# A change to a kernel

A Trainium2 kernel in Tile. Each change is traced through the code before it is run; then its result is given, and at the end why.

## The inputs

From the reference program:

~~~python
D_MODEL = 1024
BATCH = 1
SEQ = 1024
DEPTH = 2
HEAD_DIM = 64
A_HEADS = 4
A_QK_DIM = HEAD_DIM // 2
B_HEADS = 6
B_PATTERNS = ((128, 1), (512, 4), (2048, 16))
C_HEADS = 6
C_KV_HEADS = 2
C_HALF_WINDOW = 128
C_BLOCK = 128
Q_BLOCK = 128
N_ATTN_HEADS = A_HEADS + B_HEADS + C_HEADS
FFN_HIDDEN = -(-(8 * D_MODEL) // (3 * 256)) * 256
LN_EPS = 1e-5
NEG = -1e30
A_Q = A_HEADS * 2 * A_QK_DIM
A_K = A_HEADS * 2 * A_QK_DIM
A_V = A_HEADS * HEAD_DIM
B_Q = B_HEADS * HEAD_DIM
B_K = B_HEADS * HEAD_DIM
B_V = B_HEADS * HEAD_DIM
C_Q = C_HEADS * HEAD_DIM
C_K = C_KV_HEADS * HEAD_DIM
C_V = C_KV_HEADS * HEAD_DIM
IN_SPLITS = (A_Q, A_K, A_V, B_Q, B_K, B_V, C_Q, C_K, C_V)
IN_WIDTH = A_Q + A_K + A_V + B_Q + B_K + B_V + C_Q + C_K + C_V
VALUE_SLOTS = (2, 5, 8)
kernel_name = "hybrid_diff_dilated_swa_deepnorm_encoder"
_drawn_inputs = setup_inputs
def setup_inputs(seed: int = 0) -> dict:
    key = jax.random.key(seed)
    ks = jax.random.split(key, 13)
    beta = (8 * DEPTH) ** -0.25
    f32 = jnp.float32
    x = jax.random.normal(ks[0], (BATCH, SEQ, D_MODEL), f32)
    c = jax.random.normal(ks[1], (BATCH, D_MODEL), f32)
    w_ada = jax.random.normal(ks[2], (DEPTH, D_MODEL, 6 * D_MODEL), f32) * (0.1 * D_MODEL ** -0.5)
    b_ada = 0.02 * jax.random.normal(ks[3], (DEPTH, 6 * D_MODEL), f32)
    col_scale = np.ones((IN_WIDTH,), np.float32)
    off = 0
    for i, w in enumerate(IN_SPLITS):
        if i in VALUE_SLOTS:
            col_scale[off:off + w] = beta
        off += w
    w_in = jax.random.normal(ks[4], (DEPTH, D_MODEL, IN_WIDTH), f32) * (D_MODEL ** -0.5) * jnp.asarray(col_scale)
    lam = 0.1 * jax.random.normal(ks[5], (DEPTH, 4, A_QK_DIM), f32)
    subln_g = 1.0 + 0.02 * jax.random.normal(ks[6], (DEPTH, HEAD_DIM), f32)
    sink = 0.5 * jax.random.normal(ks[7], (DEPTH, C_HEADS), f32)
    w_out = jax.random.normal(ks[8], (DEPTH, D_MODEL, D_MODEL), f32) * (D_MODEL ** -0.5) * beta
    ln_g = 1.0 + 0.02 * jax.random.normal(ks[9], (DEPTH, 2, D_MODEL), f32)
    ln_b = 0.02 * jax.random.normal(ks[10], (DEPTH, 2, D_MODEL), f32)
    w_gu = jax.random.normal(ks[11], (DEPTH, D_MODEL, 2 * FFN_HIDDEN), f32) * (D_MODEL ** -0.5) * beta
    w_down = jax.random.normal(ks[12], (DEPTH, FFN_HIDDEN, D_MODEL), f32) * (FFN_HIDDEN ** -0.5) * beta
    return {"x": x, "c": c, "w_ada": w_ada, "b_ada": b_ada, "w_in": w_in, "lam": lam,
            "subln_g": subln_g, "sink": sink, "w_out": w_out, "ln_g": ln_g, "ln_b": ln_b,
            "w_gu": w_gu, "w_down": w_down}
def setup_inputs(seed=0):
    import zlib
    import numpy as np
    out = dict(_drawn_inputs(seed))
    spreads = {}
    factors = {'b_ada': 2.805, 'subln_g': 8.0, 'sink': 28.276}
    for name, (base, spread) in spreads.items():
        noise = np.random.default_rng([zlib.crc32(name.encode()), seed]).standard_normal(out[name].shape)
        drawn = base * np.exp(spread * noise) if base else spread * noise
        out[name] = __import__('jax').numpy.asarray(drawn.astype(out[name].dtype))
    for name, factor in factors.items():
        out[name] = (out[name] * factor).astype(out[name].dtype)
    return out
~~~

## The kernel

This version passes the check below. Parts that the changes do not touch are left out, as marked.

~~~python
import math
from contextlib import ExitStack
import numpy as np
import concourse.bass as bass
import concourse.tile as tile
from concourse import mybir
F32 = mybir.dt.float32
F32R = mybir.dt.float32r
F16 = mybir.dt.float16
BF16 = mybir.dt.bfloat16
I32 = mybir.dt.int32
AF = mybir.ActivationFunctionType
ALU = mybir.AluOpType
PSUM = bass.MemoryType.PSUM
DRAM = bass.MemoryType.DRAM
T = 1024
D = 1024
P = 128
NCH = 8
FH = 2816
NF = FH // P
DEPTH = 2
EPS = 1e-5
ALPHA = (2 * DEPTH) ** 0.25
BIG = 1e30
SLOPES = [float(np.float32(2.0 ** (-8.0 * i / 16))) for i in range(1, 17)]
SL_C = SLOPES[:6]
SL_A = SLOPES[6:10]
SL_B = SLOPES[10:]
C_ID, C_QS, C_BLK, C_D, C_DC = 0, 128, 136, 138, 138 + 1920
# ... lines 31 to 33 left out
C_ALL = C_I2 + 512
def const_table():
# ... lines 36 to 57 left out
    return t
def span(half):
    return half if isinstance(half, slice) else slice(half * 512, half * 512 + 512)
def parts(a, half):
    return a[half] if isinstance(a, dict) else (a[0][:, span(half)], a[1][:, span(half)])
def run_steps(gen, n=100):
    for _ in range(n):
        if next(gen, gen) is gen:
            return
def paced(gen, marks):
    n = 0
    for m in marks:
        while n < m:
            n += 1
            yield
        next(gen, None)
    for _ in gen:
        yield
class Trunk:
    def __init__(self, ctx, tc, x, c, w_ada, b_ada, w_in, lam, subln_g, sink, w_out, ln_g, ln_b, w_gu, w_down, ct, out):
        self.tc, self.nc = tc, tc.nc
        self.x, self.c, self.w_ada, self.b_ada, self.w_in = x, c, w_ada, b_ada, w_in
        self.lam, self.subln_g, self.sink, self.w_out = lam, subln_g, sink, w_out
        self.ln_g, self.ln_b, self.w_gu, self.w_down, self.ct, self.out = ln_g, ln_b, w_gu, w_down, ct, out
        pool = lambda n, **k: ctx.enter_context(tc.tile_pool(name=n, bufs=1, **k))
# ... lines 83 to 85 left out
        self.ps = pool("ps", space=PSUM)
# ... lines 87 to 89 left out
    BUFS = dict(H=16, O=16, E=3, raw=3, wh=2, wl=2, ST=4, BE=8, tab=1, V1=1, V2=2, bias=2, kc=2, HR=2, HW=16, TA=2, MM=2)
    def t(self, tag, shape=(P, 1024), dt=F32):
        self.n += 1
        if tag in ("S", "AV"):
            return self.psr.tile(list(shape), dt, tag=tag, name=f"{tag}_{self.n}", bufs=self.banks[tag])
        if tag in ("X", "WG", "TG", "MA", "MR", "EX"):
            return self.xr.tile(list(shape), dt, tag=tag, name=f"{tag}_{self.n}", bufs=self.xbufs[tag])
        pool = self.ps if tag in ("TA", "MM") else self.reg if tag in ("H", "BE", "tab", "V1", "V2", "bias", "kc", "HR", "HW") else self.sb
        return pool.tile(list(shape), dt, tag=tag, name=f"{tag}_{self.n}", bufs=self.BUFS[tag])
    def region(self):
        if self.reg is not None:
            self.reg.release()
        self.n += 1
        self.reg = self.tc.alloc_tile_pool(name=f"reg{self.n}", bufs=1, side="right", reuse_waits="tile")
    def xregion(self, **bufs):
        if self.xr is not None:
            self.xr.release()
        self.n += 1
        self.xbufs = bufs
        self.xr = self.tc.alloc_tile_pool(name=f"xr{self.n}", bufs=1, reuse_waits="tile")
    def psum(self, **banks):
        if self.psr is not None:
            self.psr.release()
        self.n += 1
        self.banks = banks
        self.psr = self.tc.alloc_tile_pool(name=f"psr{self.n}", bufs=1, space=PSUM, reuse_waits="tile")
    def small(self, shape, tag, bufs=2, dt=F32):
        self.n += 1
        return self.sb.tile(list(shape), dt, tag=tag, name=f"{tag}_{self.n}", bufs=bufs)
    def const(self, shape, name, dt=F32):
        return self.cp.tile(list(shape), dt, tag=name, name=name)
    def split(self, hi, lo, src):
        self.nc.scalar.copy(hi, src)
        self.nc.vector.tensor_tensor(out=lo, in0=src, in1=hi.bitcast(F32), op=ALU.subtract)
    def setup(self):
        nc = self.nc
        self.ident = self.const([P, P], "ident")
        nc.sync.dma_start(self.ident, self.ct[:, C_ID:C_ID + P])
        crow = self.t("E", (NCH, P))
        nc.sync.dma_start(crow, self.c.rearrange("o (k p) -> (o k) p", p=P))
        ps = self.t("MM", (P, 512))
        nc.tensor.transpose(ps[:, :NCH], crow, self.ident[:NCH, :NCH])
        self.csil = self.const([P, NCH], "csil")
        nc.scalar.activation(self.csil, ps[:, :NCH], AF.Silu)
        self.mean1 = self.const([P, 1], "mean1")
        nc.vector.memset(self.mean1, 1.0 / D)
        self.zero = self.const([1, 64], "zero", BF16)
        nc.vector.memset(self.zero, 0.0)
        self.ones = self.const([P, 1], "ones")
        nc.vector.memset(self.ones, 1.0)
        self.vec, self.der, self.lamneg, self.sinkb, self.subg = [], [], [], [], []
    def setup_vec(self, l):
        nc = self.nc
        rows = self.t("E", (80, P))
        nc.sync.dma_start(rows[0:48], self.b_ada[l].rearrange("(j p) -> j p", p=P))
        nc.sync.dma_start(rows[48:64], self.ln_g[l].rearrange("i (k p) -> (i k) p", p=P))
        nc.sync.dma_start(rows[64:80], self.ln_b[l].rearrange("i (k p) -> (i k) p", p=P))
        ps = self.t("MM", (P, 512))
        nc.tensor.transpose(ps[:, :80], rows, self.ident[:80, :80])
        v = self.const([P, 80], f"vec{l}")
        nc.vector.tensor_copy(v, ps[:, :80])
        self.vec.append(v)
        self.der.append(self.const([P, 48], f"der{l}"))
    def setup_heads(self, l):
        nc = self.nc
        if l == 0:
            self.qs = self.const([P, 8], "qs")
            nc.sync.dma_start(self.qs, self.ct[:, C_QS:C_QS + 8])
            self.blk = self.const([P, 2], "blk")
            nc.sync.dma_start(self.blk, self.ct[:, C_BLK:C_BLK + 2])
        linit = 0.8 - 0.6 * math.exp(-0.3 * l)
        g0 = self.const([P, 1], f"subg{l}")
        col = self.subln_g[l].rearrange("(p o) -> p o", o=1)
        nc.sync.dma_start(g0[:64], col)
        nc.sync.dma_start(g0[64:], col)
        g1 = self.const([P, 1], f"subgs{l}")
        nc.vector.tensor_scalar(out=g1, in0=g0, scalar1=1.0 - linit, scalar2=None, op0=ALU.mult)
        self.subg.append(g1)
        sk = self.const([P, 6], f"sink{l}")
        nc.sync.dma_start(sk, self.sink[l:l + 1, :].to_broadcast([P, 6]))
        self.sinkb.append(sk)
        lm = self.t("E", (P, 128))
        nc.sync.dma_start(lm, self.lam[l:l + 1].rearrange("o a b -> o (a b)").to_broadcast([P, 128]))
        lmv = lm.rearrange("p (a b c) -> p a b c", a=2, b=2)
        pr = self.t("E", (P, 2, 32))
        nc.vector.tensor_tensor(out=pr, in0=lmv[:, :, 0], in1=lmv[:, :, 1], op=ALU.mult)
        dot = self.small([P, 2], "lamd", 1)
        nc.vector.tensor_reduce(out=dot, in_=pr, axis=mybir.AxisListType.X, op=ALU.add)
        ex = self.small([P, 2], "lame", 1)
        nc.scalar.activation(ex, dot, AF.Exp)
        ln = self.const([P, 1], f"lamneg{l}")
        nc.vector.scalar_tensor_tensor(out=ln, in0=ex[:, 1:2], scalar=-linit, in1=ex[:, 0:1], op0=ALU.add, op1=ALU.subtract)
        self.lamneg.append(ln)
    def mod_steps(self, l):
        for l, c in [(l, c) for c in (40, 44)] + [(l + 1, c) for c in range(0, 48, 4)]:
            yield from self.mod_rows(l, c, 4, "MA", "MR")
            yield
            self.mod_finish()
    def mod_block(self, l, c, n, tag, between=None, raws=None):
        for k in self.mod_rows(l, c, n, tag, raws):
            if between is not None:
                between(k)
    def mod_rows(self, l, c, n, tag, raws=None):
        nc = self.nc
        acc = self.t(tag, (P, n * P))
        for k in range(NCH):
# ... lines 196 to 203 left out
            yield k
    def mod_finish(self):
        for a in self.pending:
            self.mod_columns(*a)
        self.pending = []
    def mod_columns(self, l, c, n, acc):
        nc = self.nc
        ps = self.t("MM", (P, 512))
# ... lines 212 to 217 left out
        else:
            nc.vector.scalar_tensor_tensor(out=d, in0=ps[:, :n], scalar=1.0, in1=v, op0=ALU.add, op1=ALU.add)
            if c // 8 in (2, 5):
                nc.vector.tensor_scalar(out=d, in0=d, scalar1=1.0 / ALPHA, scalar2=None, op0=ALU.mult)
    def load_w(self, src, kt, parts=None):
        nc = self.nc
        wh, wl = parts or (self.t("wh", dt=F32R), self.t("wl", dt=F32R))
        for k in range(0, kt, 4):
            n = min(4, kt - k)
            raw = self.t("raw", (P, 512))
            nc.sync.dma_start(raw[:, :n * P].rearrange("p (k m) -> p k m", m=P), src[k * P:(k + n) * P].rearrange("(k p) m -> p k m", p=P))
            with self.tc.high_priority():
                self.split(wh[:, k * P:(k + n) * P], wl[:, k * P:(k + n) * P], raw[:, :n * P])
        return [a[:, :kt * P].rearrange("p (k m) -> p k m", m=P) for a in (wh, wl)]
    def proj(self, ps, w, a, half, order=None):
        for _ in self.proj_steps(ps, w, a, half, order):
            pass
    def proj_steps(self, ps, w, a, half, order=None):
        nc = self.nc
        wh, wl = w
        order = order or range(len(a))
        for k in order:
            ah, al = parts(a[k], half)
            nc.tensor.matmul(ps, wh[:, k], ah, start=k == order[0], stop=False)
            yield
            nc.tensor.matmul(ps, wh[:, k], al, start=False, stop=False)
            yield
            nc.tensor.matmul(ps, wl[:, k], ah, start=False, stop=k == order[-1])
            yield
    def rsqrt(self, v, w):
        nc = self.nc
        y = self.small([P, w], "rsy", 2)
        nc.vector.tensor_scalar(out=y.bitcast(I32), in0=v.bitcast(I32), scalar1=-0.5, scalar2=1597463007.0, op0=ALU.mult, op1=ALU.add)
        for _ in range(3):
            a = self.small([P, w], "rsa", 2)
            nc.vector.tensor_tensor(out=a, in0=y, in1=y, op=ALU.mult)
            nc.vector.scalar_tensor_tensor(out=a, in0=a, scalar=-0.5, in1=v, op0=ALU.mult, op1=ALU.mult)
            z = self.small([P, w], "rsy", 2)
            nc.vector.scalar_tensor_tensor(out=z, in0=a, scalar=1.5, in1=y, op0=ALU.add, op1=ALU.mult)
            y = z
        return y
    def halves(self, tag, w=512):
        while True:
            if tag == "E":
                t = self.t("E")
                yield t[:, :w]
                yield t[:, 512:512 + w]
            else:
                yield self.t(tag, (P, w))
    def modulate(self, X, H, l, b, half, tiles, k):
        d = self.der[l]
        sl = span(half)
        h = next(tiles)
        self.nc.gpsimd.tensor_scalar(out=h, in0=X[k][:, sl], scalar1=d[:, (b + 1) * 8 + k:(b + 1) * 8 + k + 1],
                                     scalar2=d[:, b * 8 + k:b * 8 + k + 1], op0=ALU.mult, op1=ALU.add)
        self.split(*parts(H[k], half), h)
    def add_sum(self, acc, X, d, half):
        sl = span(half)
        if d == 1:
            acc.append(self.t("ST", (P, sl.stop - sl.start)))
            self.nc.gpsimd.tensor_tensor(out=acc[0], in0=X[0][:, sl], in1=X[1][:, sl], op=ALU.add)
        elif d > 1:
            self.nc.gpsimd.tensor_tensor(out=acc[0], in0=acc[0], in1=X[d][:, sl], op=ALU.add)
    def norm(self, X, l, i, half, acc, tag="ST", mod=None, fine=False):
        nc = self.nc
        sl = span(half)
# ... lines 284 to 289 left out
        sums, tiles = [], self.halves(tag, w)
# ... lines 291 to 302 left out
        for b in range(nb):
            for g in range(2):
                nc.tensor.matmul(var[:, b:b + 1], sums[g][:, b * P:(b + 1) * P], self.mean1[:, 0:1], start=g == 0, stop=g == 1)
        v = self.small([P, nb], "var")
        nc.vector.tensor_scalar(out=v, in0=var[:, :nb], scalar1=EPS / ALPHA ** 2, scalar2=None, op0=ALU.add)
# ... lines 308 to 311 left out
        for b in range(nb):
            nc.tensor.matmul(rb[:, b * P:(b + 1) * P], r[:, b:b + 1].to_broadcast([P, P]), self.ident, start=True, stop=True)
        yield
        tiles = self.halves(tag, w)
        if mod is not None:
            H, ml, mb = mod()
            sc, sh = (self.der[ml][:, 8 * j:8 * j + 8] for j in (mb + 1, mb))
            sh1 = self.small([P, 8], "sh1")
            nc.vector.tensor_tensor(out=sh1, in0=bv, in1=sc, op=ALU.mult)
            nc.vector.tensor_tensor(out=sh1, in0=sh1, in1=sh, op=ALU.add)
        for k in range(NCH):
            xs = X[k][:, sl]
            nc.vector.scalar_tensor_tensor(out=xs, in0=xs, scalar=gv[:, k:k + 1], in1=rb, op0=ALU.mult, op1=ALU.mult)
            if mod is not None:
                h = next(tiles)
                nc.gpsimd.tensor_scalar(out=h, in0=xs, scalar1=sc[:, k:k + 1], scalar2=sh1[:, k:k + 1], op0=ALU.mult, op1=ALU.add)
                self.split(*parts(H[k], half), h)
            nc.scalar.activation(xs, xs, AF.Identity, bias=bv[:, k:k + 1])
            if k % 2:
                yield
    def group_a(self, l, H, outs, side, spill):
        nc = self.nc
        w = self.w_in[l]
        L0 = self.small([P, 4, 8], "L0", 1)
        self.n += 1
        keep = self.dr.tile([4, 2, P, T], F32, name=f"ka{self.n}", tag=f"ka{self.n}")
        VT = [[self.t("O", dt=F32R).rearrange("p (b h c) -> p b h c", b=4, h=2) for _ in range(2)] for _ in range(2)]
        for half in range(2):
            sl = slice(half * 512, half * 512 + 512)
            for j in range(2):
                for s, base in ((0, 0), (1, 256)):
                    wt = self.load_w(w[:, base + j * P:base + (j + 1) * P], NCH)
                    ps = self.t(("MM", "TA")[s], (P, 512))
                    self.proj(ps, wt, H, half)
                    hi, lo = self.t("ST", (P, 512), F32R), self.t("ST", (P, 512), F32R)
                    with self.tc.high_priority():
                        if s == 0:
                            q = self.qs[:, j:j + 1]
                            nc.scalar.mul(hi, ps, q)
                            nc.vector.scalar_tensor_tensor(out=lo, in0=ps, scalar=q, in1=hi.bitcast(F32), op0=ALU.mult, op1=ALU.subtract)
                        else:
                            self.split(hi, lo, ps)
                    nc.sync.dma_start(keep[2 * j + s, 0, :, sl], hi.bitcast(F32))
                    nc.sync.dma_start(keep[2 * j + s, 1, :, sl], lo.bitcast(F32))
                    next(side, None)
                wt = self.load_w(w[:, 512 + j * P:512 + (j + 1) * P], NCH)
                ps = self.t("MM", (P, 512))
                self.proj(ps, wt, H, half)
                vt = self.t("ST", (P, 512))
                nc.scalar.copy(vt, ps)
                ps = self.t("TA", (P, 512))
                for b in range(4):
                    nc.tensor.transpose(ps[:, b * P:(b + 1) * P], vt[:, b * P:(b + 1) * P], self.ident)
                v4 = VT[j][half]
                p4 = ps.rearrange("p (b h c) -> p b h c", b=4, h=2)
                nc.scalar.copy(v4[:, :, :, 0:64], p4)
                nc.vector.tensor_tensor(out=v4[:, :, :, 64:128], in0=p4, in1=v4[:, :, :, 0:64].bitcast(F32), op=ALU.subtract)
                next(side, None)
                if j:
                    run_steps(side)
                    if half == 0:
                        side = spill
                        dt = self.t("O", (P, 2048), F16)
                        for a, b in ((0, 1024), (1024, 1920)):
                            st = self.t("E")
                            nc.sync.dma_start(st[:, :b - a], self.ct[:, C_D + a:C_D + b])
                            nc.vector.tensor_copy(dt[:, a:b], st[:, :b - a])
        yield
        stacks, raws, pr, pt = {}, {}, {}, {}
        def stack(j, m):
            Q, K = self.t("X", dt=F32R), self.t("X", dt=F32R)
            for u in range(2):
                nc.sync.dma_start(Q[64 * u:64 * u + 64].bitcast(F32), keep[2 * j, u, 32 * m:32 * m + 32].rearrange("(o p) t -> o p t", o=1).to_broadcast([2, 32, T]))
                nc.sync.dma_start(K[64 * u:64 * u + 64].bitcast(F32), keep[2 * j + 1, :, 32 * m:32 * m + 32])
            stacks[j, m] = (Q, K)
        def probs(a, i):
            j, r = a // 2, a % 2
            if i == 0:
                for m in range(2):
                    stack(j, 2 * r + m)
            e, st = [], self.small([P, 4], "Ast", 4)
            for m in range(2):
                Q, K = stacks[j, 2 * r + m]
                S = self.t("S")
                for half in range(2):
                    sl = span(half)
                    nc.tensor.matmul(S[:, sl], Q[:, i * P:(i + 1) * P], K[:, sl], start=True, stop=True)
                e.append(self.t("EX" if m else "E"))
                nc.vector.tensor_tensor_reduce(out=e[m], in0=S, in1=dt[:, 896 - i * P:1920 - i * P], op0=ALU.add, op1=ALU.min,
                                               scale=SL_A[a], scalar=BIG, accum_out=st[:, m:m + 1])
                l_out = L0[:, a, i:i + 1] if m == 0 else st[:, 2:3]
                nc.scalar.activation(e[m], e[m], AF.Exp, bias=st[:, m:m + 1], scale=-1.0, accum_out=l_out)
                if m == 0:
                    yield
            cf = self.small([P, 2], "Acf", 4)
            nc.vector.reciprocal(cf[:, 0:1], st[:, 2:3])
            nc.vector.scalar_tensor_tensor(out=cf[:, 1:2], in0=L0[:, a, i:i + 1], scalar=self.lamneg[l], in1=cf[:, 0:1], op0=ALU.mult, op1=ALU.mult)
            nc.gpsimd.tensor_scalar(out=e[1][:, 640:], in0=e[1][:, 640:], scalar1=cf[:, 1:2], scalar2=1.0, op0=ALU.mult, op1=ALU.mult)
# ... lines 410 to 468 left out
        self.xregion(X=6, EX=2)
# ... lines 470 to 490 left out
        for _ in range(self.LAST[1]):
            yield
        values(3, 3)
        self.tail = finish(1)
    def project_bc(self, l, H, kqk, kv, n):
        nc = self.nc
        js = (9, 12, 13, 0, 3, 6, 10, 1, 4, 7, 11, 2, 5, 8)
        load = lambda j: self.load_w(self.w_in[l][:, 768 + j * P:768 + (j + 1) * P], NCH)
        wn = load(js[0])
        later, late = None, False
        count = 0
        for x, j in enumerate(js):
            wt = wn
            if x + 1 < len(js):
                wn = load(js[x + 1])
            q = self.qs[:, 2 + j:3 + j] if j < 3 else self.qs[:, j - 4:j - 3] if 9 <= j < 12 else None
            for half in range(2):
                sl = slice(half * 512, half * 512 + 512)
                ps = self.t("MM", (P, 512))
                for _ in self.proj_steps(ps, wt, H, half):
                    count += 1
                    if count == n[0]:
                        count, n = 0, n[1:] + n[:1]
                        if later and late:
                            later()
                            later = None
                        late = later is not None
                        yield
                if 6 <= j < 9 or j == 13:
                    jv = 3 if j == 13 else j - 6
                    vt, vs = self.t("ST", (P, 512)), self.t("ST", (P, 512))
                    nc.scalar.copy(vt, ps)
                    def later(vt=vt, vs=vs, sl=sl, jv=jv):
                        ps = self.t("TA", (P, 512))
                        for b in range(4):
                            nc.tensor.transpose(ps[:, b * P:(b + 1) * P], vt[:, b * P:(b + 1) * P], self.ident)
                        nc.scalar.copy(vs, ps)
                        nc.sync.dma_start(kv[jv, sl].rearrange("(b p) f -> p b f", p=P), vs.rearrange("p (b f) -> p b f", f=P))
                    continue
                jq = j if j < 6 else j - 3
                hi, lo = self.t("ST", (P, 512), F32R), self.t("ST", (P, 512), F32R)
                if q is not None:
                    nc.scalar.mul(hi, ps, q)
                    nc.vector.scalar_tensor_tensor(out=lo, in0=ps, scalar=q, in1=hi.bitcast(F32), op0=ALU.mult, op1=ALU.subtract)
                else:
                    self.split(hi, lo, ps)
                nc.sync.dma_start(kqk[jq, 0, :, sl], hi.bitcast(F32))
                nc.sync.dma_start(kqk[jq, 1, :, sl], lo.bitcast(F32))
        if later:
            later()
    def fetch(self, src, tag="X"):
        t = self.t(tag)
        self.nc.sync.dma_start(t, src)
        return t
    def stack_q(self, src, r, half, tag):
        t = self.t(tag, (P, 2, 512), F32R)
        for o in range(2):
            self.nc.sync.dma_start(t[64 * o:64 * o + 64].bitcast(F32), src[:, 64 * r:64 * r + 64, span(half)].rearrange("u p t -> p u t"))
        return t
    def stack_k(self, src, r, tag):
        t = self.t(tag, dt=F32R)
        self.nc.sync.dma_start(t.bitcast(F32), src[:, 64 * r:64 * r + 64])
        return t
    def scores(self, out, Q, K):
        self.nc.tensor.matmul(out, Q[0], K, start=True, stop=False)
        self.nc.tensor.matmul(out, Q[1], K, start=False, stop=True)
    def groups_bc(self, l, kqk, kv, K, st):
# ... lines 558 to 563 left out
        V, O = {0: self.b_load(kv[0])}, {}
        def pair(j):
            if j not in O:
                O[j] = (self.t("O", dt=F32R), self.t("O", dt=F32R))
            return O[j]
        def scores():
            ks = K
            for j in range(3):
                for half in range(2):
                    if (j, half) != (0, 0):
                        yield from self.b_scores(l, j, half, kqk, ks, st)
                    if j and half == 0:
                        V[j] = self.b_load(kv[j])
                ks = []
        def values():
            for j in range(3):
                for half in range(2):
                    yield from self.b_values(half, V[j], pair(j), *st.pop((j, half)))
# ... lines 582 to 621 left out
    LAG, CLAG = 4, 2
    PACE, LEAD, HEAD = (6,), 2, 2
    LAST, MODS = (1, 1), (8, 16, 24)
    def c_setup(self, l, j):
        nc = self.nc
        sink = self.sinkb[l][:, 2 * j:2 * j + 2]
        nsk = self.small([P, 2], "Cns")
        nc.vector.tensor_scalar(out=nsk, in0=sink, scalar1=-1.0, scalar2=None, op0=ALU.mult)
        return dict(nsk=nsk, sink=sink, mn=self.small([P, 2, 8], "Cmn"), ls=self.small([P, 2, 8], "Cls"), e={}, O=None)
    def c_scores(self, h, c, i, kc):
# ... lines 632 to 636 left out
        S = self.t("S", (P, 512))
# ... lines 638 to 641 left out
        Q = c["Q"][r]
# ... lines 643 to 646 left out
    def c_values(self, l, j, c, u, vc, O):
# ... lines 648 to 677 left out
            def later(i=i, bl=bl, pt=pt):
                cols = slice(i % 4 * P, i % 4 * P + P)
                for x, b in enumerate(bl):
                    for r in range(2):
                        g = (2 * j + r) // 3
                        nc.tensor.matmul(av[64 * r:64 * r + 64, cols], vc[:, i - 1 + b, 64 * g:64 * g + 64], pt[r][:, x * P:(x + 1) * P],
                                         start=x == 0, stop=x == len(bl) - 1)
                if i % 4 == 3:
                    sl = span(i // 4)
                    self.split(O[0][:, sl], O[1][:, sl], av)
# ... lines 688 to 690 left out
        later()
    def b_load(self, kv):
        nc = self.nc
        V1 = self.t("V1", (P, 9, P))
        nc.sync.dma_start(V1[0:64, 0], kv[0:64])
        nc.sync.dma_start(V1[:, 1:8], kv[64:960].rearrange("(b p) f -> p b f", p=P))
        nc.sync.dma_start(V1[0:64, 8], kv[960:1024])
        V2 = self.t("V2", (P, 2, 4, P))
        for jt in range(2):
            nc.sync.dma_start(V2[:, jt], kv[512 * jt:512 * jt + 512].rearrange("(p c) f -> p c f", c=4))
        return V1, V2
    def b_scores(self, l, j, half, kqk, K, st, early=False):
        nc = self.nc
        own = self.small([P, 2, 4, 2, 2], "Bst", 3)
        E = [[None, None], [None, None]]
        Q = []
# ... lines 707 to 722 left out
        for lay in range(2):
            for r in range(2):
# ... lines 725 to 728 left out
                for q2 in range(2):
                    S = self.t("S", (P, 512)).rearrange("p (u k) -> p u k", u=2)
# ... lines 731 to 751 left out
        ex = self.dr.tile([2, 512, 4], F32, name=f"bx{l}{j}{half}", tag=f"bx{l}{j}{half}")
# ... lines 753 to 759 left out
        st[j, half] = (E, own, oth)
        yield
    def b_values(self, half, V, O, E, own, oth):
# ... lines 763 to 766 left out
        M = self.small([P, 16], "BM", 1)
# ... lines 768 to 805 left out
                def later(lay=lay, q=q, i=i, ks=ks, pt=pt):
                    for b in range(2):
                        n = ks[b].stop - ks[b].start
                        for r in range(2):
                            fr = slice(64 * r, 64 * r + 64)
                            v = V2[:n, b, q, fr] if lay else V1[:n, i + b, fr]
                            nc.tensor.matmul(cls[fr, q] if lay else av[fr, q * P:(q + 1) * P], v, pt[:n, (2 * b + r) * P:(2 * b + r + 1) * P],
                                             start=False, stop=lay == 1 and q == 3 and b == 1)
# ... lines 814 to 816 left out
        sl = span(half)
        self.split(O[0][:, sl], O[1][:, sl], av)
        yield
    def residual(self, X, l, b, d, half, ps):
        sl = span(half)
        self.nc.vector.scalar_tensor_tensor(out=X[d][:, sl], in0=ps, scalar=self.der[l][:, b * 8 + d:b * 8 + d + 1], in1=X[d][:, sl], op0=ALU.mult, op1=ALU.add)
    def new_h(self):
        return [(self.t("H", dt=F32R), self.t("H", dt=F32R)) for _ in range(NCH)]
    def new_hg(self):
        H = [{} for _ in range(NCH)]
        for half in range(2):
            for j in range(4):
                hi, lo = self.t("H", dt=F32R), self.t("H", dt=F32R)
                for r in range(2):
                    sl = slice(512 * r, 512 * r + 512)
                    H[4 * r + j][half] = (hi[:, sl], lo[:, sl])
        return H
    def gate(self, l, f, H, half, tag, hidden, side=iter(())):
        nc = self.nc
        sl = span(half)
# ... lines 837 to 851 left out
        for half in range(2):
# ... lines 853 to 868 left out
    def gate_all(self, l, f, H, TS, hidden, last, side):
        nc = self.nc
        q = [slice(256 * i, 256 * i + 256) for i in range(4)]
        raw = []
# ... lines 873 to 877 left out
        ah, al = self.t("wh", dt=F32R), self.t("wl", dt=F32R)
        W = {}
        def ops(name, src):
            hi, lo = self.t("WG", (P, 512), F32R), self.t("WG", (P, 512), F32R)
            self.split(hi, lo, src)
            W[name] = (hi, lo)
# ... lines 884 to 892 left out
        def quarter(name, half, j):
            if name[0] == "T":
                c = q[int(name[1]) - 1]
                return [x[:, c] for x in TS[half, j]]
            k = 4 * (name[1] == "2") + j
            c = slice(256, 512) if name[2] == "1" else slice(0, 256)
            return [x[:, c] for x in H[k][half]]
        def product(tag, w, t):
            ps = self.t(tag, (P, 512))
            wh, wl = W[w]
            for half in range(2):
                o = ps[:, 256 * half:256 * half + 256]
                for j in range(4):
                    c = slice(j * P, j * P + P)
                    th, tl = quarter(t, half, j)
                    nc.tensor.matmul(o, wh[:, c], th, start=j == 0, stop=False)
                    nc.tensor.matmul(o, wh[:, c], tl, start=False, stop=False)
                    nc.tensor.matmul(o, wl[:, c], th, start=False, stop=j == 3)
            return ps
# ... lines 912 to 918 left out
        def step(n):
            p[n] = product(*prods[n])
            next(side, None)
        def after1():
            t["a"] = new("ST")
            nc.scalar.copy(t["a"], p["P1"])
        def after6():
            t["b"] = new("ST")
            tt(t["b"], p["P6"], t["a"], ALU.add)
        def after7():
            t["c"] = new("TG")
            tt(t["c"], p["P7"], t["b"], ALU.add)
        def after5():
            t["d"] = new("TG")
            tt(t["d"], p["P5"], t["c"], ALU.add)
            tt(t["b"], p["P5"], t["b"], ALU.add)
        def after4():
            tt(t["c"], t["c"], p["P4"], ALU.subtract)
        def finish(g, u, side):
            nc.scalar.activation(g, g, AF.Silu)
            nc.gpsimd.tensor_tensor(out=u, in0=u, in1=g, op=ALU.mult)
            nc.sync.dma_start(out[:, :, side], u.rearrange("p (h c) -> p h c", h=2))
# ... lines 941 to 951 left out
        finish(t["b"], t["d"], 0)
    def down_w(self, l, fs, d, parts=None):
        return self.load_w(self.w_down[l][fs[0] * P:(fs[-1] + 1) * P, d * P:(d + 1) * P], len(fs), parts)
    def down(self, l, fs, hid, X, halves, acc=None, w=None, side=iter(()), tags=None, fine=0):
        for d in range(NCH):
            wd = w[d] if w else self.down_w(l, fs, d)
            for half in halves:
                sl = span(half)
                tag = tags[d] if tags else "S" if acc is None else ("MM", "TA")[d % 2]
                S = self.t(tag, (P, sl.stop - sl.start))
# ... lines 962 to 969 left out
    FINE, NORM = 6, (3, 3, 11, 15)
    FIRST = 4
    GROUPS = ((0, 4), (4, 8), (8, 12), (12, 16), (16, 22))
    def ffn(self, l, X, H, side, nxt):
        nc = self.nc
        hidden = [self.dr.tile([P, T], F32, name=f"hid{l}_{f}", tag=f"hid{l}_{f}") for f in range(NF)]
        TS = {}
        sums = self.sums_h(X, l, 3, TS)
        def both():
            for n in range(2 * self.FIRST):
                next(side, None)
                if n % 2:
                    next(sums)
                yield
        for half in range(2):
# ... lines 985 to 988 left out
            if half == 0:
                run_steps(side)
                xs = self.dr.tile([NCH, P, T], F32, name=f"xs{l}", tag=f"xs{l}")
# ... lines 992 to 994 left out
        mods = iter(()) if nxt is None else self.mod_steps(l)
# ... lines 996 to 998 left out
        self.xregion(X=8)
        X = [self.fetch(xs[k], "X") for k in range(NCH)]
        def load(f):
            h = self.t("E")
            nc.sync.dma_start(h, hidden[f])
            hi, lo = self.t("O", dt=F32R), self.t("O", dt=F32R)
            self.split(hi, lo, h)
            return hi, lo
# ... lines 1007 to 1010 left out
            def ahead():
                for f in groups[n + 1]:
                    more.append(load(f))
                    yield
                    yield
# ... lines 1016 to 1038 left out
        def output():
            for i in range(0, NCH, 2):
                yield from self.output(X, i, *rows)
        out = output()
        for q in range(2):
            self.down(l, fs, hid, X, (slice(512 + 256 * q, 768 + 256 * q),), None, w, out)
        run_steps(out)
    def output(self, X, i0, g, b):
        nc = self.nc
        tiles = (i0, i0 + 1)
        o = [self.t("O") for _ in tiles]
        s = [self.small([P, 3], "fin", 4) for _ in tiles]
        for kh in range(2):
            ps = [self.t(tag, (P, 512)) for tag in ("TA", "MM")]
            for k in range(4 * kh, 4 * kh + 4):
                for n, i in enumerate(tiles):
                    nc.tensor.transpose(ps[n][:, k % 4 * P:(k % 4 + 1) * P], X[k][:, i * P:(i + 1) * P], self.ident)
                if k % 4 == 1:
                    yield
            for n in range(2):
                nc.scalar.activation(o[n][:, 512 * kh:512 * kh + 512], ps[n], AF.Identity, accum_out=s[n][:, kh:kh + 1])
            if kh == 0:
                yield
        v = self.small([P, 2], "finv")
# ... lines 1063 to 1068 left out
        r = self.rsqrt(v, 2)
        for n, i in enumerate(tiles):
            nc.vector.scalar_tensor_tensor(out=o[n], in0=o[n], scalar=r[:, n:n + 1], in1=b, op0=ALU.mult, op1=ALU.add)
            nc.sync.dma_start(self.out[0, i * P:(i + 1) * P, :], o[n])
        yield
    def run(self):
        nc, tc = self.nc, self.tc
        self.setup()
        self.xregion(X=8)
        X = [self.t("X") for _ in range(NCH)]
        def load_x(i):
            st = self.t("O")
            nc.sync.dma_start(st, self.x[0, i * P:(i + 1) * P, :])
            for kh in range(2):
                ps = self.t("TA", (P, 512))
                for b in range(4):
                    k = kh * 4 + b
                    nc.tensor.transpose(ps[:, b * P:(b + 1) * P], st[:, k * P:(k + 1) * P], self.ident)
                for b in range(4):
                    k = kh * 4 + b
                    (nc.scalar.copy if b % 2 else nc.vector.tensor_copy)(X[k][:, i * P:(i + 1) * P], ps[:, b * P:(b + 1) * P])
        self.mod_block(0, 8, 8, "O", lambda k: load_x(k // 2) if k % 2 else None)
        self.setup_vec(0)
        self.region()
        self.mod_block(0, 0, 8, "O", None, "BE")
        self.mod_finish()
        self.region()
        H = self.new_h()
        def start(half):
            tiles = self.halves("ST")
            for k in range(NCH):
                self.modulate(X, H, 0, 0, half, tiles, k)
        def rest():
            for i in range(4, NCH):
                load_x(i)
                if i % 2:
                    yield
            start(1)
            self.setup_vec(1)
            yield
        start(0)
        side = rest()
        for l in range(DEPTH):
            xk = self.dr.tile([NCH, P, T], F32, name=f"xk{l}", tag=f"xk{l}")
            O = []
            self.setup_heads(l)
            kqk = self.dr.tile([10, 2, P, T], F32, name=f"kqk{l}", tag=f"kqk{l}")
            kv = self.dr.tile([4, T, P], F32, name=f"kv{l}", tag=f"kv{l}")
            self.psum(S=2)
            def spill(X=X, xk=xk):
                for k in range(NCH):
                    nc.sync.dma_start(xk[k], X[k])
                    if k % 2:
                        yield
            ga, gb = self.group_a(l, H, O, side, spill()), self.project_bc(l, H, kqk, kv, self.PACE)
            next(ga)
            with tc.manual_schedule(engines={mybir.EngineType.PE}):
                for _ in ga:
                    next(gb, None)
                self.xregion(X=8)
                self.psum(S=3, AV=1)
                K, st = [], {}
                head = self.b_scores(l, 0, 0, kqk, K, st, True)
                run_steps(gb, self.LEAD)
                for _ in head:
                    run_steps(gb, self.HEAD)
                    next(self.tail, None)
                run_steps(self.tail)
                run_steps(gb)
            self.region()
            O += self.groups_bc(l, kqk, kv, K, st)
            self.psum(S=4)
            X = [self.fetch(xk[k], "X") for k in range(NCH)]
            self.region()
            H = self.new_hg()
            side = iter(())
            for half in range(2):
                acc = []
                for d in range(NCH):
                    wt = self.load_w(self.w_out[l][:, d * P:(d + 1) * P], NCH)
                    if l == 0 and (half, d) in ((0, 0), (0, 4)):
                        self.mod_finish()
                        self.mod_block(0, 24 + 2 * d, 8, "E")
                    ps = self.t("MM", (P, 512))
                    self.proj(ps, wt, O, half, (0, 1, 5, 6, 7, 2, 3, 4))
                    self.residual(X, l, 2, d, half, ps)
                    self.add_sum(acc, X, d, half)
                    next(side, None)
                self.mod_finish()
                side = self.norm(X, l, 0, half, acc, "ST", lambda: (H, l, 3))
            def nxt():
                if not made:
                    self.region()
                    made.append(self.new_h())
                return made[0]
# ... lines 1164 to 1166 left out
            else:
                X, side = self.ffn(l, X, H, side, nxt)
                H = made[0]
# ... lines 1170 to 1172 left out
def trunk(tc, *args):
    with ExitStack() as ctx:
        Trunk(ctx, tc, *args).run()
_INS = ["x", "c", "w_ada", "b_ada", "w_in", "lam", "subln_g", "sink", "w_out", "ln_g", "ln_b", "w_gu", "w_down"]
def kernel(**inputs):
# ... lines 1178 to 1181 left out
    for name in _INS:
        a = np.ascontiguousarray(inputs[name])
        arrays[f"in_{name}"] = a
        args.append(nc.dram_tensor(f"in_{name}", a.shape, mybir.dt.from_np(a.dtype), kind="ExternalInput").ap())
    ct = const_table()
    arrays["in_ct"] = ct
    args.append(nc.dram_tensor("in_ct", ct.shape, F32, kind="ExternalInput").ap())
    args.append(nc.dram_tensor("out_0", (1, T, D), F32, kind="ExternalOutput").ap())
# ... lines 1190 to 1194 left out
~~~

## The check

Each version is built for the chip and then run in the instruction-level simulator with its race detector on. The run must end, and the outputs must be finite and agree with the reference within bounds. A version can fail by a data race, a semaphore race, a deadlock, NaN or inf, wrong values, a read of memory that it has not written, or a refusal by the build. The simulator fills memory that was never written with NaN and refuses most reads of bytes that still belong to an earlier tile. Tile gives a tile its slot at its first write; tiles of one tag take their slots in the order in which the code first writes them, while other ready work may be reordered; a deadlock over slots is found when the kernel is built. The race detector takes semaphore waits and drains, with what follows from them, as order. Queue order serves between TensorE's matmuls and transposes, except in the row-tile case below; on another engine it does not order a compute instruction's write after an earlier compute instruction's read, whatever the distance. It also counts as data races, when nothing orders them, two engines on one PSUM bank and 32-partition quadrant, reads included; two matmuls from different row tiles of one tiling mode into one bank and quadrant; and two Pool instructions in which different Q7 cores both read or both write the same 16 partitions, the cores being counted from each operand's start partition. A wait on an engine's compute instruction covers its earlier compute instructions. Most reads of SBUF or PSUM bytes last written under another tensor's name are refused, padding included.

## Change 1, to the kernel above

~~~diff
--- before.py
+++ after.py
@@ -138,6 +138,7 @@
         self.ones = self.const([P, 1], "ones")
         nc.vector.memset(self.ones, 1.0)
         self.vec, self.der, self.lamneg, self.sinkb, self.subg = [], [], [], [], []
+        self.setup_vec(0)
     def setup_vec(self, l):
         nc = self.nc
         rows = self.t("E", (80, P))
@@ -329,53 +330,110 @@
             nc.scalar.activation(xs, xs, AF.Identity, bias=bv[:, k:k + 1])
             if k % 2:
                 yield
-    def group_a(self, l, H, outs, side, spill):
+    def first(self, X, H, half, side):
+        nc = self.nc
+        d, v = self.der[0], self.vec[0]
+        def mods(k):
+            acc = self.t("raw", (P, 256))
+            for h in range(2):
+                raw = self.t("O").rearrange("p (r b c) -> p r b c", r=4, b=2)
+                src = self.w_ada[0, 512 * h:512 * h + 512].rearrange("(r p) (b c) -> p r b c", p=P, b=6)
+                for b in range(2):
+                    nc.sync.dma_start(raw[:, :, b], src[:, :, b, k * P:(k + 1) * P])
+                for r in range(4):
+                    c = self.csil[:, 4 * h + r:4 * h + r + 1]
+                    row = raw[:, r].rearrange("p b c -> p (b c)")
+                    if h + r == 0:
+                        nc.vector.tensor_scalar(out=acc, in0=row, scalar1=c, scalar2=None, op0=ALU.mult)
+                    else:
+                        nc.vector.scalar_tensor_tensor(out=acc, in0=row, scalar=c, in1=acc, op0=ALU.mult, op1=ALU.add)
+            ps = self.t("MM", (P, 512))
+            for b in range(2):
+                nc.tensor.matmul(ps[:, b:b + 1], acc[:, b * P:(b + 1) * P], self.ones[:, 0:1], start=True, stop=True)
+            nc.vector.tensor_tensor(out=d[:, k:k + 1], in0=ps[:, 0:1], in1=v[:, k:k + 1], op=ALU.add)
+            nc.vector.scalar_tensor_tensor(out=d[:, 8 + k:9 + k], in0=ps[:, 1:2], scalar=1.0, in1=v[:, 8 + k:9 + k], op0=ALU.add, op1=ALU.add)
+        if half == 0:
+            mods(0)
+        xs = [self.t("O") for _ in range(4)]
+        for i, t in enumerate(xs):
+            nc.sync.dma_start(t, self.x[0, (4 * half + i) * P:(4 * half + i + 1) * P, :])
+        out = [self.t(tag, (P, 512)) for tag in ("S", "S", "S", "S", "MM", "TA")]
+        tiles = self.halves("ST")
+        for k in range(NCH):
+            if half == 0 and k + 1 < NCH:
+                mods(k + 1)
+            raw = self.t("E")[:, :768]
+            nc.sync.dma_start(raw, self.w_in[0, k * P:(k + 1) * P, :768])
+            ps = self.t("TA", (P, 512))
+            for i, t in enumerate(xs):
+                nc.tensor.transpose(ps[:, i * P:(i + 1) * P], t[:, k * P:(k + 1) * P], self.ident)
+            nc.scalar.copy(X[k][:, span(half)], ps)
+            self.modulate(X, H, 0, 0, half, tiles, k)
+            wh, wl = self.t("wh", dt=F32R), self.t("wl", dt=F32R)
+            self.split(wh[:, :768], wl[:, :768], raw)
+            ah, al = parts(H[k], half)
+            for c in range(6):
+                w = slice(c * P, c * P + P)
+                nc.tensor.matmul(out[c], wh[:, w], ah, start=k == 0, stop=False)
+                nc.tensor.matmul(out[c], wh[:, w], al, start=False, stop=False)
+                nc.tensor.matmul(out[c], wl[:, w], ah, start=False, stop=k == NCH - 1)
+            next(side, None)
+        return out
+    def group_a(self, l, H, outs, side, spill, first):
         nc = self.nc
         w = self.w_in[l]
         L0 = self.small([P, 4, 8], "L0", 1)
         self.n += 1
         keep = self.dr.tile([4, 2, P, T], F32, name=f"ka{self.n}", tag=f"ka{self.n}")
         VT = [[self.t("O", dt=F32R).rearrange("p (b h c) -> p b h c", b=4, h=2) for _ in range(2)] for _ in range(2)]
+        def keep_qk(j, s, half, ps):
+            sl = span(half)
+            hi, lo = self.t("ST", (P, 512), F32R), self.t("ST", (P, 512), F32R)
+            with self.tc.high_priority():
+                if s == 0:
+                    q = self.qs[:, j:j + 1]
+                    nc.scalar.mul(hi, ps, q)
+                    nc.vector.scalar_tensor_tensor(out=lo, in0=ps, scalar=q, in1=hi.bitcast(F32), op0=ALU.mult, op1=ALU.subtract)
+                else:
+                    self.split(hi, lo, ps)
+            nc.sync.dma_start(keep[2 * j + s, 0, :, sl], hi.bitcast(F32))
+            nc.sync.dma_start(keep[2 * j + s, 1, :, sl], lo.bitcast(F32))
+        def keep_v(j, half, ps):
+            vt = self.t("ST", (P, 512))
+            nc.scalar.copy(vt, ps)
+            ps = self.t("TA", (P, 512))
+            for b in range(4):
+                nc.tensor.transpose(ps[:, b * P:(b + 1) * P], vt[:, b * P:(b + 1) * P], self.ident)
+            v4 = VT[j][half]
+            p4 = ps.rearrange("p (b h c) -> p b h c", b=4, h=2)
+            nc.scalar.copy(v4[:, :, :, 0:64], p4)
+            nc.vector.tensor_tensor(out=v4[:, :, :, 64:128], in0=p4, in1=v4[:, :, :, 0:64].bitcast(F32), op=ALU.subtract)
         for half in range(2):
-            sl = slice(half * 512, half * 512 + 512)
-            for j in range(2):
-                for s, base in ((0, 0), (1, 256)):
-                    wt = self.load_w(w[:, base + j * P:base + (j + 1) * P], NCH)
-                    ps = self.t(("MM", "TA")[s], (P, 512))
-                    self.proj(ps, wt, H, half)
-                    hi, lo = self.t("ST", (P, 512), F32R), self.t("ST", (P, 512), F32R)
-                    with self.tc.high_priority():
-                        if s == 0:
-                            q = self.qs[:, j:j + 1]
-                            nc.scalar.mul(hi, ps, q)
-                            nc.vector.scalar_tensor_tensor(out=lo, in0=ps, scalar=q, in1=hi.bitcast(F32), op0=ALU.mult, op1=ALU.subtract)
+            if first is not None:
+                ps = first(half, side)
+                for j in range(2):
+                    for s in range(2):
+                        keep_qk(j, s, half, ps[2 * s + j])
+                    keep_v(j, half, ps[4 + j])
+            else:
+                for j in range(2):
+                    for s in range(3):
+                        wt = self.load_w(w[:, 256 * s + j * P:256 * s + (j + 1) * P], NCH)
+                        ps = self.t(("MM", "TA")[s % 2], (P, 512))
+                        self.proj(ps, wt, H, half)
+                        if s < 2:
+                            keep_qk(j, s, half, ps)
                         else:
-                            self.split(hi, lo, ps)
-                    nc.sync.dma_start(keep[2 * j + s, 0, :, sl], hi.bitcast(F32))
-                    nc.sync.dma_start(keep[2 * j + s, 1, :, sl], lo.bitcast(F32))
-                    next(side, None)
-                wt = self.load_w(w[:, 512 + j * P:512 + (j + 1) * P], NCH)
-                ps = self.t("MM", (P, 512))
-                self.proj(ps, wt, H, half)
-                vt = self.t("ST", (P, 512))
-                nc.scalar.copy(vt, ps)
-                ps = self.t("TA", (P, 512))
-                for b in range(4):
-                    nc.tensor.transpose(ps[:, b * P:(b + 1) * P], vt[:, b * P:(b + 1) * P], self.ident)
-                v4 = VT[j][half]
-                p4 = ps.rearrange("p (b h c) -> p b h c", b=4, h=2)
-                nc.scalar.copy(v4[:, :, :, 0:64], p4)
-                nc.vector.tensor_tensor(out=v4[:, :, :, 64:128], in0=p4, in1=v4[:, :, :, 0:64].bitcast(F32), op=ALU.subtract)
-                next(side, None)
-                if j:
-                    run_steps(side)
-                    if half == 0:
-                        side = spill
-                        dt = self.t("O", (P, 2048), F16)
-                        for a, b in ((0, 1024), (1024, 1920)):
-                            st = self.t("E")
-                            nc.sync.dma_start(st[:, :b - a], self.ct[:, C_D + a:C_D + b])
-                            nc.vector.tensor_copy(dt[:, a:b], st[:, :b - a])
+                            keep_v(j, half, ps)
+                        next(side, None)
+            run_steps(side)
+            if half == 0:
+                side = spill
+                dt = self.t("O", (P, 2048), F16)
+                for a, b in ((0, 1024), (1024, 1920)):
+                    st = self.t("E")
+                    nc.sync.dma_start(st[:, :b - a], self.ct[:, C_D + a:C_D + b])
+                    nc.vector.tensor_copy(dt[:, a:b], st[:, :b - a])
         yield
         stacks, raws, pr, pt = {}, {}, {}, {}
         def stack(j, m):
@@ -1076,52 +1134,32 @@
         self.setup()
         self.xregion(X=8)
         X = [self.t("X") for _ in range(NCH)]
-        def load_x(i):
-            st = self.t("O")
-            nc.sync.dma_start(st, self.x[0, i * P:(i + 1) * P, :])
-            for kh in range(2):
-                ps = self.t("TA", (P, 512))
-                for b in range(4):
-                    k = kh * 4 + b
-                    nc.tensor.transpose(ps[:, b * P:(b + 1) * P], st[:, k * P:(k + 1) * P], self.ident)
-                for b in range(4):
-                    k = kh * 4 + b
-                    (nc.scalar.copy if b % 2 else nc.vector.tensor_copy)(X[k][:, i * P:(i + 1) * P], ps[:, b * P:(b + 1) * P])
-        self.mod_block(0, 8, 8, "O", lambda k: load_x(k // 2) if k % 2 else None)
-        self.setup_vec(0)
-        self.region()
-        self.mod_block(0, 0, 8, "O", None, "BE")
-        self.mod_finish()
         self.region()
         H = self.new_h()
-        def start(half):
-            tiles = self.halves("ST")
-            for k in range(NCH):
-                self.modulate(X, H, 0, 0, half, tiles, k)
+        self.psum(S=4)
         def rest():
-            for i in range(4, NCH):
-                load_x(i)
-                if i % 2:
-                    yield
-            start(1)
+            yield
+            self.setup_heads(0)
+            yield
+            yield
             self.setup_vec(1)
-            yield
-        start(0)
         side = rest()
+        first = lambda half, side: self.first(X, H, half, side)
         for l in range(DEPTH):
             xk = self.dr.tile([NCH, P, T], F32, name=f"xk{l}", tag=f"xk{l}")
             O = []
-            self.setup_heads(l)
+            if l:
+                self.setup_heads(l)
             kqk = self.dr.tile([10, 2, P, T], F32, name=f"kqk{l}", tag=f"kqk{l}")
             kv = self.dr.tile([4, T, P], F32, name=f"kv{l}", tag=f"kv{l}")
-            self.psum(S=2)
             def spill(X=X, xk=xk):
                 for k in range(NCH):
                     nc.sync.dma_start(xk[k], X[k])
                     if k % 2:
                         yield
-            ga, gb = self.group_a(l, H, O, side, spill()), self.project_bc(l, H, kqk, kv, self.PACE)
+            ga, gb = self.group_a(l, H, O, side, spill(), None if l else first), self.project_bc(l, H, kqk, kv, self.PACE)
             next(ga)
+            self.psum(S=2)
             with tc.manual_schedule(engines={mybir.EngineType.PE}):
                 for _ in ga:
                     next(gb, None)
~~~

### Trace

1. The diff, hunk by hunk.
 - `setup` calls `self.setup_vec(0)` at its end (tags E and MM, consts vec0 and der0).
 - New `first`: tags raw, O, MM, S x4, TA, E, ST, wh, wl; writes der0 columns 0..15, `X[k]` and `H[k]`, and the six A projections for one half.
 - `group_a` takes `first` and gains `keep_qk` and `keep_v`. The per-j side steps move, and `side = spill` after half 0 stays.
 - `run` drops `load_x`, two `mod_block` calls, a `mod_finish`, one `region` and `start`. It adds `psum(S=4)`, a new `rest`, and `setup_heads(0)` inside `rest`, and moves `psum(S=2)` after `next(ga)`.

2. `setup_vec(0)`. It needs `self.ident`, loaded earlier in `setup`, and the lists, which the line just above creates. It transposes 80 rows into an MM bank and copies to vec0. The definitions precede the use, so this closes.

3. `mods(k)` shapes. `raw` is [P,4,2,128] over a 1024-word O tile. `src[:, :, b, k*P:(k+1)*P]` is [P,4,128] and fills `raw[:, :, b]`. For h=0, r=0 the row is 256 wide, the same as `acc`, and `csil` column 0 multiplies input rows 0..127. For h=1, r=3 it is column 7 and rows 896..1023. The matmul of `acc[:, b*P:(b+1)*P]` with `ones` sums over partitions to a [128,1] column. The column b=0 plus `v[:, k]` goes to `d[:, k]`, and b=1 plus 1.0 plus `v[:, 8+k]` goes to `d[:, 8+k]`. `modulate` with b=0 reads `d[:, 8+k]` as scale and `d[:, k]` as shift. The values agree.

4. Do the two `start=True` matmuls in one bank spoil each other? The second clears the bank's written bits but not the data, as the Trainium skill's PSUM page states, and nothing accumulates onto column 0 afterwards. Each vector instruction takes one PSUM tensor. Closed.

5. PSUM space: MM 2 + TA 2 + S 4 tiles of (P,512) is 8 banks of 2 KiB per partition, exactly the eight. The later `psum(S=2)` uses 1024-word tiles, again 4 banks, and follows `next(ga)`, by which time all readers of the first S tiles have been written in the code.

6. Can slots deadlock?
 - TA, half 0: transposes for k=0, then `out[5]`, then k=1..7 through the other slot, then two `keep_v` tiles. `out[5]` is held to the end and one slot rotates.
 - MM: `mods(0)`, `mods(1)`, then `out[4]` held; `mods(2)` to `mods(7)` and `setup_vec(1)` rotate through the other.
 - O: 4 xs, two raws per `mods`, at most 4 VT and `dt`, against 16 slots; the raws free as they are consumed.
 - ST tiles each free after a split or DMA.
 No cycle shows.

7. Projection operands. `raw` E holds w_in rows k*128.. and columns 0..767. Column block c goes to `out[c]`: Q0, Q1, K0, K1, V0, V1. `keep_qk(j, s, half, ps[2*s+j])` picks 0, 2 for j=0 and 1, 3 for j=1, and `keep_v` picks `ps[4+j]`. `start=k == 0` and `stop=k == NCH-1` bound each bank's group, and each group has its own bank. Correct.

8. `self.qs` is read by `keep_qk`. In half 0 the side is `rest()`: call k=0 reaches its first yield, k=1 runs `setup_heads(0)`, k=2 the third yield, k=3 `setup_vec(1)`. The load of `qs` therefore stands before `keep_qk`. Closed by the `next(side, None)` in `first`.

9. The side in half 1. After half 0, `run_steps(side)` is followed by `side = spill`, so the second trip is `first(1, spill)`. Inside, `next(side, None)` ends every trip of k. The question is what `spill` reads:
 `nc.sync.dma_start(xk[k], X[k])` with `if k % 2: yield`.
 It takes the whole 1024 columns of `X[k]`, two tiles per call.

10. Who has written columns 512..1023 of `X[k]` by then? Only `nc.scalar.copy(X[k][:, span(half)], ps)` with half=1, one k per trip.
 - Trip k=0: `X[0]` is completed, then call 1 stores `X[0]` and `X[1]`. `X[1]` columns 512.. are unwritten.
 - Trip k=1: `X[1]` is completed, then call 2 stores `X[2]` and `X[3]`, both half unwritten.
 - Trip k=2: call 3 stores `X[4]`, `X[5]`. Trip k=3: call 4 stores `X[6]`, `X[7]`; `spill` is then spent.
 So for seven of eight tiles the store comes in the code before the write of the upper half.

11. Could the scheduler turn this round? Dependencies follow the traced order: the later scalar copy into `X[1]` is a write after the DMA's read and waits for it. The read therefore comes first on every schedule, and it is no race. In the old code, `run_steps(side)` drained the old `rest`, with `load_x(4..7)`, before `spill` became the side. The removed block held that guarantee.

12. Are those bytes anything but unwritten? X tiles come from `xregion(X=8)`, the first such region in `run`, and nothing printed writes columns 512.. of `X[1]` earlier, half 0 covering only 0..511. The DMA would read memory never written under that tile. If the read itself were let through, NaN would go to `xk` and return through `self.fetch(xk[k], "X")` into the residual.

13. Remaining places. `mod_finish` at (0,0) of w_out meets whatever `pending` holds. `mod_rows`, which fills it, is partly left out, as is `__init__`; the old code queued two blocks before its first `mod_finish`, so the list existed beforehand. The l=1 path of `group_a` uses `load_w` columns 256*s + j*128 and banks MM, TA, MM as before; its X is complete before `spill`.

14. Weighing: one fault is certain on every schedule, the store of `X[1]` and onward before their upper halves are written. NaN further on is only its consequence. The forecast is a refused read of never-written memory, at the first `spill` call of half 1.

Verdict before the run: it reads memory that it has not written, or goes out of bounds (chance of passing: 3 in 100).

### Result

The version read memory that it had not written, or went out of bounds.

~~~text
RuntimeError: Attempt to read data for sbuf tensor X_7_93 (id: 16) accessed memory that's partially uninitialized
~~~

## Trying a fix

Steps 9 to 12 found this fault: the refused name begins with X_7, likely `X[1]` by the printed `self.n` counts. A repair must put each store after its own tile's upper half; holding back half 1's side calls in `first` does so while keeping stores and projections interleaved.

~~~diff
--- before.py
+++ after.py
@@ -378,5 +378,6 @@
                 nc.tensor.matmul(out[c], wh[:, w], al, start=False, stop=False)
                 nc.tensor.matmul(out[c], wl[:, w], ah, start=False, stop=k == NCH - 1)
-            next(side, None)
+            if half == 0 or k % 2:
+                next(side, None)
         return out
     def group_a(self, l, H, outs, side, spill, first):
~~~

In half 1 the side now runs at k = 1, 3, 5 and 7, when `spill` stores exactly `X[k - 1]` and `X[k]`, both complete. Half 0 keeps its calls, so `qs` and `vec1` are still set up. No tile or PSUM bank is added. The build already succeeded, which speaks against a slot deadlock. What remains is a race or wrong value in the new modulation or projection code that the refusal hid; the printed indices agree, so passing is likely. Chance of passing: 86 in 100.

The patched version passed the check.

The run confirms that the stores of half 1 follow the copies they read, and the check met no second fault behind the refusal; the patched version was not run on a chip. The patch cures the fault. It gives up only the stores' earlier places among the trips of half 1. Yielding after every tile in `spill` was another place to mend. The tie of `X_7` to `X[1]` guesses at the left-out `__init__`.

## Why change 1 failed

The deciding rules are the check's, that unwritten memory may as a rule not be read, and the order of the code: Tile keeps a store ahead of a later copy into its source. Before the change, the whole of `rest` preceded `side = spill`. A chip's result would be wrong too (not run): stale bytes go to `xk` and return through `self.fetch(xk[k], "X")` into the residual.

The trace in hindsight. Steps 9 and 10 decided it: two tiles stored per call against one completed per trip. The count of seven tiles in eight holds when recounted.

Step 11 is false in "`run_steps(side)` drained the old `rest`, with `load_x(4..7)`": the old half 0 called `next(side, None)` six times, and the second call had already traced `load_x(6)` and `load_x(7)`; `run_steps` had nothing left to load. Step 6 is too wide in "ST tiles each free after a split or DMA": the `vt` of `keep_v` is an ST tile that frees after its transposes; its conclusion is not changed by that.

The first result settles the read. Step 13 rested partly on the unprinted `mod_rows` and `__init__`; the patched version shares those lines and passed, so its `mod_finish` doubt closes for the check.

To carry over. When a change moves a generator's `next` calls into a loop that now produces the data the generator stores, count tiles stored per call against tiles completed per trip, including the columns each store covers.
